# A change to a kernel

A Trainium2 kernel in Tile. Each change is traced through the code before it is run; then its result is given, and at the end why.

## The inputs

From the reference program:

~~~python
D_MODEL = 4096
BATCH = 1
SEQ = 128
DEPTH = 1
DEC_BATCH = 1
DEC_SEQ = 256
PAST_LEN = 128
GRID_W = 64
MIX_WIDTH = D_MODEL
RET_DK = 256
RET_DV = 256
RET_HEADS = D_MODEL // 512
RET_WIDTH = RET_HEADS * RET_DV
GDN_DK = 128
GDN_DV = 128
GDN_HEADS = D_MODEL // 256
GDN_WIDTH = GDN_HEADS * GDN_DV
CONV_K = 5
CHUNK = 64
ROPE_BASE = 10000.0
EPS = 1e-6
PROJ_SIZES = (RET_HEADS * RET_DK, RET_HEADS * RET_DK, RET_WIDTH, RET_WIDTH,
              GDN_HEADS * GDN_DK * 2 + GDN_WIDTH, GDN_WIDTH,
              GDN_HEADS, GDN_HEADS, GDN_HEADS, GDN_HEADS)
PROJ_DIM = sum(PROJ_SIZES)
kernel_name = "hybrid_retention_gdn_diffusion_step"
_first_inputs = setup_inputs
_narrow_inputs = setup_inputs
~~~

The reference program's inputs, by name, type and shape:

~~~text
x_prompt: float32 [1, 128, 4096]
x_sample: float32 [1, 256, 4096]
state_ret_fwd: float32 [1, 1, 8, 256, 256]
state_ret_bwd: float32 [1, 1, 8, 256, 256]
state_gdn_fwd: float32 [1, 1, 16, 128, 128]
state_gdn_bwd: float32 [1, 1, 16, 128, 128]
c: float32 [1, 4096]
c_ctx: float32 [4096]
w_ada: float32 [1, 4096, 12288]
b_ada: float32 [1, 12288]
norm_w: float32 [1, 4096]
w_in: float32 [1, 4096, 16448]
ret_decay_fwd: float32 [1, 8]
ret_decay_bwd: float32 [1, 8]
conv_w: float32 [1, 5, 6144]
gdn_a_log_fwd: float32 [1, 16]
gdn_a_log_bwd: float32 [1, 16]
gdn_dt_bias_fwd: float32 [1, 16]
gdn_dt_bias_bwd: float32 [1, 16]
gdn_norm_w: float32 [1, 128]
w_out: float32 [1, 4096, 4096]
final_norm_w: float32 [4096]
~~~

## The kernel

This version passes the check below. Parts that the changes do not touch are left out, as marked.

~~~python
from contextlib import ExitStack
import concourse.bass as bass
import concourse.tile as tile
from concourse import mybir
from concourse._compat import with_exitstack
F32 = mybir.dt.float32
F32R = mybir.dt.float32r
AF = mybir.ActivationFunctionType
ALU = mybir.AluOpType
AX = mybir.AxisListType
PSUM = bass.MemoryType.PSUM
DRAM = bass.MemoryType.DRAM
D = 4096
NK = 32
T = 384
EPS = 1e-6
NEG = -1e30
C_ID, C_TF, C_TB, C_NF, C_NB, C_ONE, C_SEL = 0, 128, 256, 384, 512, 640, 768
C_N = 770
R_ROPE, R_D, R_T = 0, 512, 896
R_N = 902
SEGS = ((0, 128), (128, 384))
SIZES = (2, 2, 2, 2, 4, 4, 4, 4, 4, 4)
LENT = (9, 13, 17, 21)
FIRST = (0, 1, 2, 3) + LENT
STAGES = (tuple((g, 0, 2) for g in FIRST),
          tuple((g, 2, 4) for g in FIRST),
          tuple((g, 4, 6) for g in FIRST),
          tuple((g, 6, 8) for g in FIRST) + ((25, 0, 8), (29, 0, 8)),
          tuple((g, 8, 12) for g in (0, 1) + LENT) + ((28, 0, 8),),
          ((0, 12, 16), (1, 12, 16), (20, 0, 16), (16, 0, 8)),
          ((0, 16, 20), (1, 16, 20), (8, 0, 20), (12, 0, 8)),
          ((0, 20, 24), (1, 20, 24), (24, 0, 24)),
          ((0, 24, 28), (1, 24, 28), (15, 0, 24)))
TAIL = 8
ADA_RING = 5
RAW_LIVE = 8
SLOT = 1000.0
PRE = 5
RING = 5
RAW_RING = 4
PACE = 1.4
CG = 166e3
CR = 45e3
COST = {"gates": 35e3, "gdn": CG, "ret": CR}
FMIN = 0.5
FLOOR = 600.0
GATE = 1500
FMAX = 1.0
MARGIN = 1200.0
MIN_SLOT = 500.0
AHEAD = 5
LAST = 10
XLEAD = 4
LEAD = 3
GATE_W = 384
GATE_END = 10
WAIT1 = 5000
WAIT2 = 8000
@with_exitstack
def hybrid_step(ctx: ExitStack, tc: tile.TileContext, x_prompt, x_sample, state_ret_fwd, state_ret_bwd,
                state_gdn_fwd, state_gdn_bwd, c, c_ctx, w_ada, b_ada, norm_w, w_in, ret_decay_fwd,
                ret_decay_bwd, conv_w, gdn_a_log_fwd, gdn_a_log_bwd, gdn_dt_bias_fwd, gdn_dt_bias_bwd,
                gdn_norm_w, w_out, final_norm_w, consts, rconsts, y_prompt, y_sample, new_ret_fwd,
                new_ret_bwd, new_gdn_fwd, new_gdn_bwd):
    nc = tc.nc
    V, A, G, PE, SP = nc.vector, nc.scalar, nc.gpsimd, nc.tensor, nc.sync
    ctx.enter_context(tc.manual_schedule())
    x_unit = [x_prompt[0], x_sample[0, 0:128], x_sample[0, 128:256]]
    y_unit = [y_prompt[0], y_sample[0, 0:128], y_sample[0, 128:256]]
    w_ada, w_in, w_out = w_ada[0], w_in[0], w_out[0]
    s_ret = (state_ret_fwd[0, 0], state_ret_bwd[0, 0])
    s_gdn = (state_gdn_fwd[0, 0], state_gdn_bwd[0, 0])
    n_ret = (new_ret_fwd[0, 0], new_ret_bwd[0, 0])
    n_gdn = (new_gdn_fwd[0, 0], new_gdn_bwd[0, 0])
    const = ctx.enter_context(tc.tile_pool(name="const", bufs=1))
    upool = ctx.enter_context(tc.tile_pool(name="upool", bufs=1))
    wpool = ctx.enter_context(tc.tile_pool(name="wpool", bufs=2))
    dpool = ctx.enter_context(tc.tile_pool(name="dpool", bufs=1, space=DRAM))
    ps_main = ctx.enter_context(tc.tile_pool(name="ps_main", bufs=1, space=PSUM))
    uh, ul = [None] * (NK // 2), [None] * (NK // 2)
    def pair(part, m, dtype=F32R):
        return upool.tile([128, 2, T], dtype, tag=f"{part}{m}", name=f"{part}{m}")
    def high(k):
        return uh[k // 2][:, k % 2]
    def low(k):
        return ul[k // 2][:, k % 2]
    ident = const.tile([128, 128], F32, name="ident")
    half_c = const.tile([128, 2, 12], F32, name="half_c")
    ones = const.tile([128, 32], F32, name="ones")
    cst = const.tile([128, 2 * NK + 32], F32, name="cst")
    mid_ctx = ExitStack()
    mid = mid_ctx.enter_context(tc.tile_pool(name="mid", bufs=1))
    rawp = mid_ctx.enter_context(tc.tile_pool(name="rawp", bufs=1))
    neg = mid.tile([128, 2, 128], F32, name="neg")
    cw = mid.tile([128, 240], F32, name="cw")
    gnw = mid.tile([128, 1], F32, name="gnw")
    rcon = mid.tile([128, R_N], F32, name="rcon")
    gt_beta = mid.tile([128, 2, 16, 3], F32, name="gt_beta")
    gt_ngc = mid.tile([128, 2, 16, 3], F32, name="gt_ngc")
    gt_eg = mid.tile([128, 2, 16, 3], F32, name="gt_eg")
    gt_neg = mid.tile([128, 2, 16, 3], F32, name="gt_neg")
    gt_egt = mid.tile([128, 2, 16, 3], F32, name="gt_egt")
    gt_ket = mid.tile([128, 2, 16, 3], F32, name="gt_ket")
    lgam = mid.tile([128, 2, 8], F32, name="lgam")
    rq_dec = mid.tile([128, 2, 2, 8], F32, name="rq_dec")
    rk_dec = mid.tile([128, 2, 8], F32, name="rk_dec")
    G.memset(ones, 1.0)
    G.memset(half_c[:, 0], -0.5)
    G.memset(half_c[:, 1], 0.5)
    def power(out, x, plus):
        n = 1
        for v in x.shape[1:]:
            n *= v
        e = half_c[:, plus, 0:n]
        if len(x.shape) == 3:
            e = e.rearrange("p (a b) -> p a b", a=x.shape[1])
        elif len(x.shape) == 4:
            e = e.rearrange("p (a b c) -> p a b c", a=x.shape[1], b=x.shape[2])
        G.tensor_tensor(out, x, e, op=ALU.pow)
    d_part = dpool.tile([32, 128, 4 * T], F32, name="d_part")
    d_gc = dpool.tile([96, 128], F32, name="d_gc")
    d_m = [dpool.tile([48, 1024], F32, name=f"d_m{i}") for i in range(2)]
    d_x = [dpool.tile([48, 1024], F32, name=f"d_x{i}") for i in range(2)]
    d_mix = [dpool.tile([128, T], F32, name=f"d_mix{i}") for i in range(NK)]
    d_gate = dpool.tile([2, D], F32, name="d_gate")
    bg_list = []
    urgent = []
    clock = {"next": 0.0, "now": 0.0}
    left, due = {}, {}
    def pace(tag, ns):
        base = -ns if ns and ns < 0 else (SLOT if ns is None else max(MIN_SLOT, PACE * ns))
        if tag[0] not in COST:
            return base
        left[tag] = left.get(tag, COST[tag[0]]) - base
        if ns and ns < 0:
            return base
        kind, p = tag
        rem, end = max(left[tag], base), tag
        if kind != "gdn" and p < 7:
            rem, end = rem + COST["gdn"], ("gdn", p + 1)
        return max(FLOOR, base * min(FMAX, max(FMIN, (due[end] - clock["now"] - MARGIN) / rem)))
    def bg_step():
        while urgent:
            try:
                return pace(("urgent", 0), next(urgent[0]))
            except StopIteration:
                urgent.pop(0)
        while bg_list:
            tag, job = bg_list[0]
            try:
                return pace(tag, next(job))
            except StopIteration:
                bg_list.pop(0)
        return SLOT
    def bg_drain(tag=None):
        while bg_list and (tag is None or any(t == tag for t, _ in bg_list)):
            bg_step()
    def slot(ns):
        clock["now"] += ns
        clock["next"] -= ns
        if clock["next"] <= 0:
            clock["next"] = max(clock["next"], -SLOT) + bg_step()
    oc = {}
    def load_piece(src, chunks, k0, nk, ring=None):
        shape = [128, nk, len(chunks), chunks[0][1]]
        if ring:
            raw = ring(shape)
        else:
            raw = wpool.tile(shape, F32, tag="raw", name="raw", bufs=RAW_RING)
        for i, (c0, cn) in enumerate(chunks):
            SP.dma_start(out=raw[:, :, i, :],
                         in_=src[k0 * 128:(k0 + nk) * 128, c0:c0 + cn].rearrange("(k p) n -> p k n", p=128))
        return raw
    later = []
    def split_tile(raw, shape, place=None):
        if place:
            h, lo = place
        else:
            h = wpool.tile(shape, F32R, tag="wh", name="wh", bufs=RING)
            lo = wpool.tile(shape, F32R, tag="wl", name="wl", bufs=RING)
        A.copy(h, raw)
        V.tensor_tensor(lo, raw, h.bitcast(F32), op=ALU.subtract)
        if later:
            later.pop(0)()
        return h, lo
    class Gemm:
        slots = 1920.0
        def __init__(self, kind, src, chunks, ks, done, pre=None, rows=None):
            self.kind, self.src, self.chunks, self.done, self.pre = kind, src, chunks, done, pre
            self.ks = ks
            self.rows = rows or (lambda k: k)
            self.ps = self.ps_alloc = self.raw = None
            self.batch, self.lend = 2, None
            self.hold = []
            self.pieces = [(self, i) for i in range(len(ks))]
        def prepare(self, i):
            if i % 2 == 0:
                self.raw = load_piece(self.src, self.chunks, self.rows(self.ks[i]), min(2, len(self.ks) - i))
            return split_tile(self.raw[:, i % 2], [128, 2, 256], self.lend and self.lend(i))
        def compute(self, i, hl):
            if self.ps is None:
                if self.ps_alloc:
                    self.ps = [self.ps_alloc(n) for n in range(3)]
                else:
                    if self.kind == "T":
                        while urgent:
                            bg_step()
                    shape, m = ([128, T], 4) if self.kind == "T" else ([128, 512], 3)
                    self.ps = [ps_main.tile(shape, F32, tag=f"mm{n}", name=f"mm{n}") for n in range(m)]
            if self.pre and i + PRE >= len(self.ks):
                self.pre()
                self.pre = None
            self.hold.append((i, hl))
            end = len(self.ks) - 1
            if i < end and (i == 0 or i > end - self.batch):
                return 1 if self.lend and self.lend(i) else 0
            for n, ps in enumerate(self.ps):
                for m, (h, lo) in self.hold:
                    k = self.ks[m]
                    st, sp = m == 0, m == end
                    if self.kind == "T":
                        wh = h[:, n // 2, (n % 2) * 128:(n % 2) * 128 + 128]
                        wl = lo[:, n // 2, (n % 2) * 128:(n % 2) * 128 + 128]
                        PE.matmul(ps, wh, high(k), start=st, stop=False)
                        PE.matmul(ps, wh, low(k), start=False, stop=False)
                        PE.matmul(ps, wl, high(k), start=False, stop=sp)
                        slot(3 * 160)
                    else:
                        a, b = high(k)[:, n * 128:n * 128 + 128], low(k)[:, n * 128:n * 128 + 128]
                        PE.matmul(ps, a, h, start=st, stop=False)
                        PE.matmul(ps, a, lo, start=False, stop=False)
                        PE.matmul(ps, b, h, start=False, stop=sp)
                        slot(3 * 213)
                if i == end:
                    self.done(n, ps)
            n = len([m for m, _ in self.hold if m == i or not (self.lend and self.lend(m))])
            self.hold = []
            return n
    class Gates:
        slots = 0.0
        def __init__(self, done):
            self.done = done
            self.ps = None
            self.pieces = [(self, i) for i in range(0, NK, 8)]
        def prepare(self, i):
            raw = load_piece(w_in, [(16384, 64)], i, 8)
            return split_tile(raw[:, :, 0], [128, 8, 64])
        def compute(self, i, hl):
            h, lo = hl
            if self.ps is None:
                self.ps = ps_main.tile([64, T], F32, tag="mm3", name="gps")
            for j in range(8):
                k = i + j
                PE.matmul(self.ps, h[:, j], high(k), start=(k == 0), stop=False)
                PE.matmul(self.ps, h[:, j], low(k), start=False, stop=False)
                PE.matmul(self.ps, lo[:, j], high(k), start=False, stop=(k == NK - 1))
            if i + 8 == NK:
                self.done(self.ps)
            return 1
    class Ada:
        slots = 450.0
        def __init__(self, c0, width, ps_alloc, done, ring):
            self.c0, self.width, self.ps_alloc, self.done, self.ring = c0, width, ps_alloc, done, ring
            self.ps = None
            self.pieces = [(self, i) for i in range(0, width // 256 * NK, 4)]
        def prepare(self, i):
            return load_piece(w_ada, [(self.c0 + 256 * (i // NK), 256)], i % NK, 4, self.ring)
        def compute(self, i, raw):
            if self.ps is None:
                self.ps = self.ps_alloc()
            cs = slice(256 * (i // NK), 256 * (i // NK) + 256)
            for q in range(4):
                k = i % NK + q
                PE.matmul(self.ps[32 * q:32 * q + 32, cs], cst[:, 2 * k:2 * k + 32], raw[:, q, 0],
                          start=(k < 4), stop=(k >= NK - 4), tile_position=(0, 32 * q))
            slot(450)
            if i + 4 == self.width // 256 * NK:
                self.done(self.ps)
            return 1
    class GateSum:
        slots = 0.0
        def __init__(self, c0, width):
            self.c0, self.width = c0, width
            self.pieces = [(self, i) for i in range(0, NK, 2)]
        def prepare(self, i):
            raw = load_piece(w_ada, [(2 * D + self.c0, self.width)], i, 2)
            if i == 0:
                tag = (lambda v: f"ga{v}") if oc else (lambda v: "gsb")
                self.acc = [(oc["sb"] if oc else mx).tile([128, T], F32, tag=tag(v), name="gacc", bufs=2)
                            for v in range(2)]
            def add(q):
                for v, acc in enumerate(self.acc):
                    a, w = acc[:, 0:self.width], cst[:, 2 * (i + q) + v:2 * (i + q) + v + 1]
                    if i + q == 0:
                        V.tensor_scalar(a, raw[:, q, 0], scalar1=w, scalar2=None, op0=ALU.mult)
                    else:
                        V.scalar_tensor_tensor(out=a, in0=raw[:, q, 0], scalar=w, in1=a, op0=ALU.mult, op1=ALU.add)
            while later:
                later.pop(0)()
            add(0)
            if i + 2 < NK:
                later.append(lambda: add(1))
            else:
                add(1)
        def compute(self, i, hl):
            if i + 2 == NK:
                urgent.append(self.fin())
            return 1
        def fin(self):
            n, sb = self.width // 2, self.acc[0]
            parts = [(32 * q, q // 2, n * (q % 2)) for q in range(4)]
            yield GATE
            ps = ps_main.tile([128, T // 2], F32, tag="mm3", name="gsum")
            for r, v, o in parts:
                PE.matmul(ps[r:r + 32, 0:n], ones, self.acc[v][:, o:o + n], start=True, stop=True, tile_position=(0, r))
            yield
            for r, v, o in parts:
                c0 = 2 * D + self.c0 + o
                G.dma_start(out=sb[r:r + 32, 0:n], in_=b_ada[0, c0:c0 + n].partition_broadcast(32))
            yield 2000
            V.tensor_tensor(sb[:, 0:n], ps[:, 0:n], sb[:, 0:n], op=ALU.add)
            for r, v, o in parts:
                G.dma_start(out=d_gate[v:v + 1, self.c0 + o:self.c0 + o + n], in_=sb[r:r + 1, 0:n])
            clock["gate"] = self.c0 + self.width
    class Do:
        slots = 0.0
        def __init__(self, fn, wall=False):
            self.fn, self.wall = fn, wall
            self.pieces = [(self, 0)]
        def prepare(self, i):
            return None
        def compute(self, i, hl):
            self.fn()
            return 1
    dues = {}
    def run_pieces(pieces):
        t = 0.0
        for obj, i in pieces:
            if (id(obj), i) in dues:
                due[dues[id(obj), i]] = t
            t += obj.slots
        ready, nxt = {}, 0
        out = {"do": 0, "ada": 0, "w": 0}
        room = {"do": len(pieces), "ada": ADA_RING - 1, "w": RING - 1}
        kind = lambda o: "do" if isinstance(o, (Do, GateSum)) else ("ada" if isinstance(o, Ada) else "w")
        for idx, (obj, i) in enumerate(pieces):
            while nxt < len(pieces) and (nxt <= idx or not getattr(pieces[nxt - 1][0], "wall", False) and out[kind(pieces[nxt][0])] < room[kind(pieces[nxt][0])]):
                o, j = pieces[nxt]
                ready[nxt] = o.prepare(j)
                out[kind(o)] += 1
                nxt += 1
            out[kind(obj)] -= obj.compute(i, ready.pop(idx))
    st_ctx = ExitStack()
    st = st_ctx.enter_context(tc.tile_pool(name="st", bufs=1))
    ps_st = st_ctx.enter_context(tc.tile_pool(name="ps_st", bufs=2, space=PSUM))
    con = st.tile([128, C_N], F32, tag="spill", name="con", bufs=2)
    boot = st.tile([64, 4, 128], F32, tag="spill", name="boot", bufs=2)
    crow = boot[:, 0]
    SP.dma_start(out=con, in_=consts)
    SP.dma_start(out=crow[0:32], in_=c_ctx.rearrange("(k p) -> k p", p=128))
    SP.dma_start(out=crow[32:64], in_=c[0].rearrange("(k p) -> k p", p=128))
    V.tensor_copy(ident, con[:, C_ID:C_ID + 128])
    V.tensor_copy(neg.rearrange("p d s -> p (d s)"), con[:, C_NF:C_NF + 256])
    def psb():
        return ps_st.tile([128, 512], F32, tag="s", name="s")
    ps = psb()
    PE.transpose(ps[:, 0:64], crow, ident[0:64, 0:64])
    G.memset(cst[:, 2 * NK:], 0.0)
    A.activation(cst[:, 0:2 * NK].rearrange("p (k b) -> p b k", b=2), ps[:, 0:64].rearrange("p (b k) -> p b k", b=2), AF.Silu)
    brow, nrow, grow = boot[:, 1], boot[0:32, 2], boot[0:1, 3]
    vrow = st.tile([120, 2, 128], F32, tag="u32", name="vrow", bufs=2)
    G.dma_start(out=brow, in_=b_ada[0, 0:2 * D].rearrange("(k p) -> k p", p=128))
    G.dma_start(out=nrow, in_=norm_w[0].rearrange("(k p) -> k p", p=128))
    G.dma_start(out=grow, in_=gdn_norm_w[0:1, :])
    for i in range(2):
        n0 = 120 * i
        G.dma_start(out=vrow[:, i], in_=conv_w[0].rearrange("t (n p) -> (t n) p", p=128)[n0:n0 + 120])
    bT = st.tile([128, 64], F32, name="bT")
    nT = st.tile([128, 32], F32, name="nT")
    ps = psb()
    PE.transpose(ps[:, 0:64], brow, ident[0:64, 0:64])
    PE.transpose(ps[:, 64:96], nrow, ident[0:32, 0:32])
    PE.transpose(ps[:, 96:97], grow, ident[0:1, 0:1])
    for i in range(2):
        PE.transpose(ps[:, 128 + 120 * i:248 + 120 * i], vrow[:, i], ident[0:120, 0:120])
    V.tensor_copy(bT, ps[:, 0:64])
    V.tensor_copy(nT, ps[:, 64:96])
    V.tensor_copy(gnw, ps[:, 96:97])
    V.tensor_copy(cw, ps[:, 128:368])
    ring = lambda shape: st.tile(shape, F32, tag="adar", name="adar", bufs=ADA_RING)
    sx = st.tile([128, 3, NK // 2], F32, name="sx")
    ss = st.tile([128, 3], F32, name="ssx")
    rx = st.tile([128, 3], F32, name="rx")
    xs = [pair("uh", m, F32).rearrange("p k (n c) -> p k n c", n=3) for m in range(NK // 2)]
    def xload(m):
        for n in range(3):
            xv = xs[m][:, :, n]
            SP.dma_start(out=xv, in_=x_unit[n][:, 256 * m:256 * m + 256].rearrange("p (k c) -> p k c", c=128))
            junk = st.tile([128, 2, 128], F32, tag="u32" if n < 2 else "asb", name="junk", bufs=2)
            if n < 2:
                A.activation(junk, xv, AF.Square, accum_out=sx[:, n, m:m + 1])
            else:
                V.tensor_tensor(junk, xv, xv, op=ALU.mult)
                V.tensor_reduce(sx[:, n, m:m + 1], junk, axis=AX.XY, op=ALU.add)
    def xnorm():
        V.tensor_reduce(ss, sx, axis=AX.X, op=ALU.add)
        V.tensor_scalar(ss, ss, scalar1=1.0 / D, scalar2=EPS, op0=ALU.mult, op1=ALU.add)
        power(rx, ss, 0)
        xscale(0)
        G.dma_start(out=rcon, in_=rconsts)
    shT = st.tile([128, NK, 2], F32, name="shT")
    mT = st.tile([128, NK, 2], F32, name="mT")
    bounds = [sum(SIZES[:i]) for i in range(len(SIZES) + 1)]
    def ada_done(s, which):
        k0, nk = bounds[s], SIZES[s]
        def done(ps):
            sb = st.tile([128, 512], F32, tag="asb", name="asb", bufs=2)
            A.copy(sb[:, 0:128 * nk], ps[:, 0:128 * nk])
            bg_list.append((("u", s), fin(sb)))
            if which:
                bg_list.append((("u", s), uprep(s)))
        def fin(sb):
            yield 1000
            p2 = psb()
            for q in range(nk):
                PE.transpose(p2[:, 128 * q:128 * q + 128], sb[:, 128 * q:128 * q + 128], ident)
            yield
            p2v = p2[:, 0:128 * nk].rearrange("p (q g b) -> p q b g", g=4, b=32)[:, :, 0:2]
            bb = bT[:, 32 * which + k0:32 * which + k0 + nk].unsqueeze(2).to_broadcast([128, nk, 2])
            out = (mT if which else shT)[:, k0:k0 + nk]
            V.tensor_reduce(out, p2v, axis=AX.X, op=ALU.add)
            V.tensor_tensor(out, out, bb, op=ALU.add)
            if which:
                V.scalar_tensor_tensor(out=out, in0=out, scalar=1.0,
                                       in1=nT[:, k0:k0 + nk].unsqueeze(2).to_broadcast([128, nk, 2]),
                                       op0=ALU.add, op1=ALU.mult)
        return done
    def xscale(s):
        for m in range(bounds[s] // 2, bounds[s + 1] // 2):
            for n in range(3):
                V.tensor_scalar(xs[m][:, :, n], xs[m][:, :, n], scalar1=rx[:, n:n + 1], scalar2=None, op0=ALU.mult)
    def uprep(s):
        for m in range(bounds[s] // 2, bounds[s + 1] // 2):
            pk = []
            for j in range(2):
                ps = psb()
                for n in range(3):
                    PE.transpose(ps[:, 128 * n:128 * n + 128], xs[m][:, j, n], ident)
                pk.append(ps)
                yield
            uh[m], ul[m] = pair("uh", m), pair("ul", m)
            for j, ps in enumerate(pk):
                k = 2 * m + j
                u32 = st.tile([128, T], F32, tag="u32", name="u32", bufs=2)
                for b, (s0, s1) in enumerate(SEGS):
                    V.tensor_scalar(u32[:, s0:s1], ps[:, s0:s1], scalar1=mT[:, k, b:b + 1],
                                    scalar2=shT[:, k, b:b + 1], op0=ALU.mult, op1=ALU.add)
                A.copy(high(k), u32)
                V.tensor_tensor(low(k), u32, high(k).bitcast(F32), op=ALU.subtract)
                yield
        if s + 1 < len(SIZES):
            xscale(s + 1)
    groups = []
    for p in range(8):
        groups.append(("T", [(10240 + 256 * p, 256), (8192 + 256 * p, 256)]))
        groups.append(("T", [(12288 + 256 * p, 256), (14336 + 256 * p, 256)]))
        groups.append(("N", [(256 * p, 256), (2048 + 256 * p, 256)]))
        groups.append(("N", [(4096 + 256 * p, 256), (6144 + 256 * p, 256)]))
    rts = [{} for _ in range(16)]
    owner = lambda g: (("gdn", "ret")[g // 2 % 2], g // 4)
    kept = {}
    live = []
    def new_raw(owner):
        while len(live) >= RAW_LIVE:
            bg_drain(live[0])
            assert live[0] != owner
            o = live[0]
            while live and live[0] == o:
                live.pop(0)
        live.append(owner)
        return rawp.tile([128, 768], F32, tag="raw", name="rawt", bufs=RAW_LIVE)
    def part_done(g, first, k1):
        if g >= 4 and g not in LENT:
            return (spill_done(g, groups[g][0]),)
        pre, done = sum_done(g, None if first else "sbuf", False)
        if g in LENT:
            def pre():
                if first:
                    kept[g] = [pair("ul", NK // 2 - 2 * LENT.index(g) - 1 - i, F32).rearrange("p k t -> p (k t)")
                               for i in range(2)]
            if k1 == max(b for st in STAGES for h, _, b in st if h == g):
                add = done
                def done(n, ps):
                    add(n, ps)
                    if n == (3 if groups[g][0] == "T" else 2):
                        for i in range(2):
                            G.dma_start(out=d_part[g][:, 768 * i:768 * i + 768], in_=kept[g][i])
        return done, pre
    def sum_done(g, partial, last):
        kind, own, rt = groups[g][0], owner(g), rts[g // 2]
        def pre():
            if partial != "sbuf":
                kept[g] = [new_raw(own) for _ in range(2)]
            if partial == "dram":
                for i in range(2):
                    G.dma_start(out=kept[g][i], in_=d_part[g][:, 768 * i:768 * i + 768])
        def done(n, ps):
            box = kept[g]
            if kind == "T":
                t = box[n // 2][:, T * (n % 2):T * (n % 2) + T]
                if partial:
                    V.tensor_tensor(t, ps, t, op=ALU.add)
                else:
                    A.copy(t, ps)
            else:
                for i in range(2):
                    t = box[i][:, 256 * n:256 * n + 256]
                    if partial:
                        V.tensor_tensor(t, ps[:, 256 * i:256 * i + 256], t, op=ALU.add)
                    else:
                        (A.copy if i else V.tensor_copy)(t, ps[:, 256 * i:256 * i + 256])
            if last and n == (3 if kind == "T" else 2):
                for i, nm in enumerate("vz" if g % 2 else ("qk" if own[0] == "ret" else "kq")):
                    rt[nm] = box[i]
                if g % 2 == 0:
                    bg_list.append((own, gdn(own[1], rt) if own[0] == "gdn" else ret(own[1], rt)))
        return pre, done
    def spill_done(g, kind):
        box = {}
        def done(n, ps):
            if n == 0:
                box["t"] = st.tile([128, 4 * T], F32, tag="spill", name="spill", bufs=2)
            t = box["t"]
            if kind == "T":
                (A.copy if n % 2 else V.tensor_copy)(t[:, T * n:T * n + T], ps)
            else:
                for i in range(2):
                    o = 768 * i + 256 * n
                    (A.copy if i else V.tensor_copy)(t[:, o:o + 256], ps[:, 256 * i:256 * i + 256])
            if n == (3 if kind == "T" else 2):
                G.dma_start(out=d_part[g], in_=t)
        return done
    def interleave(a, b):
        out = []
        ia = ib = 0
        while ia < len(a) or ib < len(b):
            if ib >= len(b) or (ia < len(a) and ia * len(b) <= ib * len(a)):
                out.append(a[ia])
                ia += 1
            else:
                out.append(b[ib])
                ib += 1
        return out
    def ada_units(ada):
        return [ada[i:i + 2] for i in range(0, len(ada), 2)]
    def flat(units):
        return [p for u in units for p in (u if isinstance(u, list) else [u])]
    def ada_pieces(s):
        ps = [Ada(128 * bounds[s] + D * w, 128 * SIZES[s], lambda: ps_st.tile([128, 512], F32, tag="ada", name="ada"),
                  ada_done(s, w), ring) for w in range(2)]
        return ps[0].pieces + ps[1].pieces
    xl = []
    for m in range(NK // 2):
        xl += Do(lambda m=m: xload(m)).pieces
    xl += Do(xnorm).pieces
    pieces = xl[:XLEAD] + interleave(ada_pieces(0), xl[XLEAD:])
    ahead = ada_pieces(1)
    reached = {}
    for s, segs in enumerate(STAGES):
        gp = []
        for g, k0, k1 in segs:
            gp += Gemm(groups[g][0], w_in, groups[g][1], list(range(k0, k1)), *part_done(g, k0 == 0, k1)).pieces
            reached[g] = k1
        tail = min(TAIL, len(gp) // 2)
        pieces += Do(lambda s=s: bg_drain(("u", s)), s == 0).pieces + flat(interleave(ada_units(ahead), gp[:-tail]))
        ahead = ada_pieces(s + 2) if s + 2 < len(SIZES) else []
        n = len(ahead) * tail // len(gp)
        n -= n % 2
        pieces += flat(interleave(gp[-tail:], ada_units(ahead[:n])))
        ahead = ahead[n:]
    def bank():
        return ps_bg.tile([128, 512], F32, tag="bg", name="bg")
    def conv(dst, x, ct):
        w = lambda t: cw[:, 48 * t + ct:48 * t + ct + 1]
        A.activation(dst, x, AF.Copy, scale=w(2))
        for t in (0, 1, 3, 4):
            o = t - 2
            for a, b in SEGS:
                lo, hi = max(a, a - o), min(b, b - o)
                V.scalar_tensor_tensor(out=dst[:, lo:hi], in0=x[:, lo + o:hi + o], scalar=w(t),
                                       in1=dst[:, lo:hi], op0=ALU.mult, op1=ALU.add)
            yield 650
    def softplus(x, y, s, ac):
        V.tensor_scalar(y, x, scalar1=-1.0, scalar2=None, op0=ALU.mult)
        V.tensor_tensor(y, y, x, op=ALU.min)
        A.activation(y, y, AF.Exp)
        yield 500
        V.tensor_scalar(s, y, scalar1=2.0, scalar2=None, op0=ALU.add)
        V.reciprocal(s, s)
        yield 1200
        V.tensor_tensor(s, s, y, op=ALU.mult)
        V.tensor_tensor(y, s, s, op=ALU.mult)
        V.tensor_scalar(ac, y, scalar1=2.0 / 17.0, scalar2=2.0 / 15.0, op0=ALU.mult, op1=ALU.add)
        yield 900
        for m in (13, 11, 9, 7, 5, 3, 1):
            V.tensor_tensor(ac, ac, y, op=ALU.mult)
            V.tensor_scalar(ac, ac, scalar1=2.0 / m, scalar2=None, op0=ALU.add)
            yield 600
        V.tensor_tensor(ac, ac, s, op=ALU.mult)
        V.tensor_scalar(x, x, scalar1=0.0, scalar2=None, op0=ALU.max)
        V.tensor_tensor(x, x, ac, op=ALU.add)
        yield 900
    def gates(graw):
        sh = [128, 2, 16, 3]
        gall = mx.tile([128, 4, 96], F32, tag="S", name="gall", bufs=2)
        ga, t1, t2, t3 = (gall[:, i].rearrange("p (d h n) -> p d h n", d=2, h=16) for i in range(4))
        con = mx.tile([128, 3, 128], F32, tag="acc", name="con2", bufs=2)
        par = mx.tile([128, 5, 16], F32, tag="d15", name="par", bufs=2)
        G.dma_start(out=con[:, 0:2], in_=consts[:, C_TF:C_TF + 256].rearrange("p (a b) -> p a b", a=2))
        G.dma_start(out=con[:, 2], in_=consts[:, C_ONE:C_ONE + 128])
        for d, (a, b, r) in enumerate(((gdn_dt_bias_fwd, gdn_a_log_fwd, ret_decay_fwd),
                                       (gdn_dt_bias_bwd, gdn_a_log_bwd, ret_decay_bwd))):
# ... lines 624 to 661 left out
        gT = mx.tile([96, 128], F32, tag="d15", name="gT", bufs=2)
# ... lines 663 to 679 left out
    def u3(ap):
        return ap.rearrange("p (n t) -> p n t", n=3)
    def gdn(p, rt):
        own = ("gdn", p)
        kT = rt["k"].rearrange("p (i t) -> p i t", i=2)
        qT = rt["q"].rearrange("p (i t) -> p i t", i=2)
        heads = (2 * p, 2 * p + 1)
        gr = []
        S = []
        for i, h in enumerate(heads):
            t = mx.tile([128, 2, T], F32, tag="gr", name="gr", bufs=2)
            G.dma_start(out=t, in_=d_gc.rearrange("(d h n) t -> h d (n t)", d=2, h=16)[h].partition_broadcast(128))
            gr.append(t)
            t = mx.tile([128, 2, 2, 128], F32, tag="S", name="S", bufs=2)
# ... lines 694 to 696 left out
        for x, base in ((kT, 16), (qT, 0)):
            acc = [mx.tile([128, T], F32, tag="acc", name="acc", bufs=2) for _ in range(2)]
# ... lines 699 to 704 left out
        ss = mx.tile([128, 2, 2, 3], F32, tag="ss", name="ss")
        rs = mx.tile([128, 2, 2, 3], F32, tag="rs", name="rs")
        nk = mx.tile([128, 2, 3], F32, tag="nk", name="nk")
        r2 = mx.tile([128, 2, 3], F32, tag="r2", name="r2")
        nb = mx.tile([128, 2, 2, 3], F32, tag="nb", name="nb")
        br = mx.tile([128, 2, 2, 3], F32, tag="br", name="br")
        kts = mx.tile([128, 2, 2, 3], F32, tag="kts", name="kts")
        cq = mx.tile([128, 2, 3], F32, tag="cq", name="cq")
# ... lines 713 to 740 left out
        for i in range(2):
            t = mx.tile([128, 4, 128], F32, tag="kt", name="kt", bufs=2)
# ... lines 743 to 750 left out
        U = mx.tile([128, 2, 6, 128], F32, tag="U", name="U")
# ... lines 752 to 772 left out
        dd = mx.tile([128, 12, 32], F32, tag="d15", name="dd", bufs=2)
# ... lines 774 to 783 left out
        M = mx.tile([128, 32, 32], F32, tag="M", name="M")
        G.dma_start(out=M[0:48].rearrange("p i j -> p (i j)"), in_=dm)
        yield
        tmp = mx.tile([128, 1024], F32, tag="tmp", name="tmp")
# ... lines 788 to 822 left out
        P1 = mx.tile([128, 6, 32], F32, tag="d15", name="P1", bufs=2)
# ... lines 824 to 855 left out
        P2 = mx.tile([128, 6, 64], F32, tag="d15", name="P2", bufs=2)
# ... lines 857 to 868 left out
        yield
        while "v" not in rt:
            yield
        vT = rt["v"].rearrange("p (i t) -> p i t", i=2)
        zT = rt["z"].rearrange("p (i t) -> p i t", i=2)
        acc = [mx.tile([128, T], F32, tag="acc", name="acc", bufs=2) for _ in range(2)]
# ... lines 875 to 892 left out
        wk = [mx.tile([128, 8, 128], F32, tag=tg, name="wk") for tg in ("M", "tmp")]
# ... lines 894 to 910 left out
        def vnew(units):
            pp = []
            for i in range(2):
                ps = bank()
                for j, (d, n, src) in enumerate(units):
                    PE.matmul(ps[:, 128 * j:128 * j + 128], U[:, d, 3 * i + n], vn[i][:, 0] if src is None else xx[i][:, src],
                              start=True, stop=True)
                pp.append(ps)
# ... lines 919 to 956 left out
        for i, h in enumerate(heads):
            o = mx.tile([128, 3, 128], F32, tag="d15", name="o", bufs=2)
# ... lines 959 to 968 left out
        c2 = mx.tile([128, 2, 3], F32, tag="c2", name="c2")
# ... lines 970 to 987 left out
    def ret(h, rt):
        q, k = (rt[x].rearrange("p (n c) -> p n c", n=3) for x in "qk")
        S = mx.tile([128, 2, 2, 256], F32, tag="M", name="Sr")
        for d in range(2):
            G.dma_start(out=S[:, :, d], in_=s_ret[d][h].rearrange("(a p) v -> p a v", p=128))
        W = mx.tile([128, 1536], F32, tag="U", name="Wr")
        PT, Dm = W[:, 0:640], W[:, 640:1024]
        dif, Db = rcon[:, R_D:R_D + 384], W[:, 1024:1408]
        V.tensor_scalar(Dm, dif, scalar1=0.0, scalar2=lgam[:, 0, h:h + 1], op0=ALU.max, op1=ALU.mult)
        V.tensor_scalar(Db, dif, scalar1=0.0, scalar2=lgam[:, 1, h:h + 1], op0=ALU.min, op1=ALU.mult)
        yield 600
# ... lines 999 to 1003 left out
        for x in (q, k):
# ... lines 1005 to 1007 left out
            t = mx.tile([128, 4, 2, 2, 64], F32, tag="tmp", name="rt")
# ... lines 1009 to 1019 left out
        for nm, x in (("q", q), ("k", k)):
            t = mx.tile([128, 2, T], F32, tag="gr", name="qkT", bufs=2)
# ... lines 1022 to 1028 left out
        kd = mx.tile([128, 2, 256], F32, tag="kt", name="kd", bufs=2)
# ... lines 1030 to 1046 left out
        for n in (1, 2):
# ... lines 1048 to 1051 left out
            yield
        while "v" not in rt:
            yield
        v, gz = (rt[x].rearrange("p (n c) -> p n c", n=3) for x in "vz")
# ... lines 1056 to 1063 left out
        o = [mx.tile([128, 2, 256], F32, tag="S", name="o_r", bufs=2) for _ in range(2)]
# ... lines 1065 to 1072 left out
        ss = mx.tile([128, 3], F32, tag="ss", name="ssr")
# ... lines 1074 to 1078 left out
        so = mx.tile([128, 2, 2, 256], F32, tag="tmp", name="so_r")
# ... lines 1080 to 1099 left out
    def gates_done(ps):
        graw = mx.tile([64, T], F32, tag="acc", name="graw", bufs=2)
        V.tensor_copy(graw, ps)
        bg_list.append((("gates", -1), gates(graw)))
    mx = ps_bg = x64 = None
    mx_ctx = ExitStack()
    def open_mixers():
        nonlocal mx, ps_bg, x64
        bg_drain()
        st_ctx.close()
        mx = mx_ctx.enter_context(tc.tile_pool(name="mx", bufs=1))
        ps_bg = mx_ctx.enter_context(tc.tile_pool(name="ps_bg", bufs=4, space=PSUM))
        x64 = [mx.tile([128, 6, 64], F32, name=f"x64_{d}") for d in range(2)]
        G.memset(x64[0][0:32, :, 32:64], 0.0)
        G.memset(x64[1][96:128, :, 0:32], 0.0)
    pieces += Do(open_mixers).pieces + Gates(gates_done).pieces
    gate_sums = [GateSum(c0, min(GATE_W, D - c0)).pieces for c0 in range(0, D, GATE_W)]
    for p in range(8):
        gp = []
        for g in range(4 * p, 4 * p + 4):
# ... lines 1120 to 1122 left out
            gm = Gemm(kind, w_in, chunks, list(range(k0, NK)), done, pre)
            if g % 4 == 0 and g:
                dues[id(gm), max(0, len(gm.pieces) - PRE)] = ("gdn", g // 4 - 1)
            gp += gm.pieces
        if p:
# ... lines 1128 to 1131 left out
    def mix_load(j):
        bg_drain(("ret" if j // 2 % 2 else "gdn", j // 4))
        while urgent:
            bg_step()
        mixl[j] = mx.tile([128, T], F32, tag="gsb", name="mixl", bufs=2)
        G.dma_start(out=mixl[j], in_=d_mix[rowk[j]])
    def mix_put(j):
        A.copy(high(j), mixl[j])
        V.tensor_tensor(low(j), mixl[j], high(j).bitcast(F32), op=ALU.subtract)
    def open_out():
        bg_drain()
        mx_ctx.close()
        mid_ctx.close()
        oc["sb"] = ctx.enter_context(tc.tile_pool(name="op", bufs=1))
        oc["ps"] = ctx.enter_context(tc.tile_pool(name="ps_out", bufs=1, space=PSUM))
        oc["hw"] = oc["sb"].tile([128, 3, D], F32, name="hw")
        oc["sq"] = oc["sb"].tile([128, 3, 8], F32, name="sq")
        oc["rstd"] = oc["sb"].tile([128, 3], F32, name="rstd")
    def final(n):
        hw, r = oc["hw"], oc["rstd"][:, n:n + 1]
        V.tensor_reduce(r, oc["sq"][:, n], axis=AX.X, op=ALU.add)
        V.tensor_scalar(r, r, scalar1=1.0 / D, scalar2=EPS, op0=ALU.mult, op1=ALU.add)
        power(r, r, 0)
# ... lines 1155 to 1164 left out
    def out_done(c0):
        box = {}
        cs = slice(c0, c0 + 512)
        def pre():
            if not oc:
                open_out()
            bg_drain(("out", c0 - 512))
            op = oc["sb"]
            assert clock["gate"] >= c0 + 512
            box["x"] = op.tile([128, 3, 512], F32, tag="xo", name="xo", bufs=1)
            box["g"] = op.tile([128, 2, 512], F32, tag="go", name="go")
            box["w"] = op.tile([128, 512], F32, tag="wo", name="wo")
# ... lines 1177 to 1180 left out
        def done(n, ps):
            bg_list.append((("out", c0), rest(n, ps)))
        def rest(n, ps):
            yield
            t = oc["sb"].tile([128, 512], F32, tag="to", name="to", bufs=3)
            V.tensor_tensor(t, ps, box["g"][:, min(n, 1)], op=ALU.mult)
            yield
            V.tensor_tensor(t, t, box["x"][:, n], op=ALU.add)
            yield
            V.tensor_tensor(oc["hw"][:, n, cs], t, box["w"], op=ALU.mult)
            A.activation(t, t, AF.Square, accum_out=oc["sq"][:, n, c0 // 512:c0 // 512 + 1])
            yield
            if c0 + 512 == D:
                yield from final(n)
        return pre, done
    def place(i):
        m = i - NK + LAST
        return m >= 0 and [t[m].rearrange("p k t -> p (k t)")[:, 0:512].rearrange("p (a b) -> p a b", a=2)
                           for t in (uh, ul)]
    behind = []
    for i in range(8):
# ... lines 1202 to 1204 left out
        if i % 2:
            gm.ps_alloc = lambda n: oc["ps"].tile([128, 512], F32, tag=f"o{n}", name=f"o{n}")
        if i == 7:
            gm.batch, gm.lend = LAST, place
        if i == 0:
            dues[id(gm), 27 - AHEAD] = ("gdn", 7)
            dues[id(gm), 29 - AHEAD] = ("ret", 7)
            seq = pieces[-AHEAD:] + gm.pieces
            del pieces[-AHEAD:]
# ... lines 1214 to 1224 left out
_INS = ["x_prompt", "x_sample", "state_ret_fwd", "state_ret_bwd", "state_gdn_fwd", "state_gdn_bwd", "c", "c_ctx",
        "w_ada", "b_ada", "norm_w", "w_in", "ret_decay_fwd", "ret_decay_bwd", "conv_w", "gdn_a_log_fwd",
        "gdn_a_log_bwd", "gdn_dt_bias_fwd", "gdn_dt_bias_bwd", "gdn_norm_w", "w_out", "final_norm_w"]
_OUTS = [(1, 128, 4096), (1, 256, 4096), (1, 1, 8, 256, 256), (1, 1, 8, 256, 256), (1, 1, 16, 128, 128),
# ... lines 1229 to 1247 left out
def kernel(**inputs):
# ... lines 1249 to 1257 left out
    for name, a in named:
        arrays[f"in_{name}_dram"] = a
        args.append(nc.dram_tensor(f"in_{name}_dram", a.shape, _mybir.dt.from_np(a.dtype), kind="ExternalInput").ap())
    for i, shape in enumerate(_OUTS):
        args.append(nc.dram_tensor(f"out_{i}_dram", shape, F32, kind="ExternalOutput").ap())
# ... lines 1263 to 1267 left out
~~~

## The check

Each version is built for the chip and then run in the instruction-level simulator with its race detector on. The run must end, and the outputs must be finite and agree with the reference within bounds. A version can fail by a data race, a semaphore race, a deadlock, NaN or inf, wrong values, a read of memory that it has not written, or a refusal by the build. The simulator fills memory that was never written with NaN and refuses most reads of bytes that still belong to an earlier tile. Tile gives a tile its slot at its first write; tiles of one tag take their slots in the order in which the code first writes them, while other ready work may be reordered; a deadlock over slots is found when the kernel is built.

## Change 1, to the kernel above

~~~diff
--- before.py
+++ after.py
@@ -39,14 +39,17 @@
 PRE = 5
 RING = 5
 RAW_RING = 4
-PACE = 1.4
-CG = 166e3
-CR = 45e3
-COST = {"gates": 35e3, "gdn": CG, "ret": CR}
+PACE = 1.0
+CG = 130e3
+CR = 28e3
+SPLIT = 690.0
+STEP = 300.0
+BACKLOG = 1500.0
+COST = {"gates": 26e3, "gdn": CG, "ret": CR}
 FMIN = 0.5
 FLOOR = 600.0
 GATE = 1500
-FMAX = 1.0
+FMAX = 2.0
 MARGIN = 1200.0
 MIN_SLOT = 500.0
 AHEAD = 5
@@ -126,7 +129,9 @@
     d_gate = dpool.tile([2, D], F32, name="d_gate")
     bg_list = []
     urgent = []
-    clock = {"next": 0.0, "now": 0.0}
+    clock = {"next": 0.0, "now": 0.0, "dve": 0.0}
+    def dve(ns):
+        clock["dve"] = max(clock["dve"], clock["now"]) + ns
     left, due = {}, {}
     def pace(tag, ns):
         base = -ns if ns and ns < 0 else (SLOT if ns is None else max(MIN_SLOT, PACE * ns))
@@ -143,13 +148,17 @@
     def bg_step():
         while urgent:
             try:
-                return pace(("urgent", 0), next(urgent[0]))
+                ns = next(urgent[0])
+                dve(STEP)
+                return pace(("urgent", 0), ns)
             except StopIteration:
                 urgent.pop(0)
         while bg_list:
             tag, job = bg_list[0]
             try:
-                return pace(tag, next(job))
+                ns = next(job)
+                dve(STEP if ns is None or ns < 0 else ns)
+                return pace(tag, ns)
             except StopIteration:
                 bg_list.pop(0)
         return SLOT
@@ -159,7 +168,7 @@
     def slot(ns):
         clock["now"] += ns
         clock["next"] -= ns
-        if clock["next"] <= 0:
+        if clock["next"] <= 0 and clock["dve"] - clock["now"] < BACKLOG:
             clock["next"] = max(clock["next"], -SLOT) + bg_step()
     oc = {}
     def load_piece(src, chunks, k0, nk, ring=None):
@@ -181,6 +190,7 @@
             lo = wpool.tile(shape, F32R, tag="wl", name="wl", bufs=RING)
         A.copy(h, raw)
         V.tensor_tensor(lo, raw, h.bitcast(F32), op=ALU.subtract)
+        dve(SPLIT)
         if later:
             later.pop(0)()
         return h, lo
@@ -286,11 +296,14 @@
         def prepare(self, i):
             raw = load_piece(w_ada, [(2 * D + self.c0, self.width)], i, 2)
             if i == 0:
+                while urgent and not oc:
+                    bg_step()
                 tag = (lambda v: f"ga{v}") if oc else (lambda v: "gsb")
                 self.acc = [(oc["sb"] if oc else mx).tile([128, T], F32, tag=tag(v), name="gacc", bufs=2)
                             for v in range(2)]
             def add(q):
                 for v, acc in enumerate(self.acc):
+                    dve(1.5 * self.width)
                     a, w = acc[:, 0:self.width], cst[:, 2 * (i + q) + v:2 * (i + q) + v + 1]
                     if i + q == 0:
                         V.tensor_scalar(a, raw[:, q, 0], scalar1=w, scalar2=None, op0=ALU.mult)
@@ -511,6 +524,7 @@
                 t = box[n // 2][:, T * (n % 2):T * (n % 2) + T]
                 if partial:
                     V.tensor_tensor(t, ps, t, op=ALU.add)
+                    dve(SPLIT)
                 else:
                     A.copy(t, ps)
             else:
~~~

### Trace

1. The diff in order.
 - Constants: `PACE` 1.4→1.0, `CG`/`CR`/gates cost lowered, `FMAX` 1.0→2.0; new `SPLIT`, `STEP`, `BACKLOG`. Python numbers only.
 - `clock["dve"]` and `dve(ns)`: a build-time estimate.
 - `bg_step`: stores the yielded `ns`, calls `dve`, then `pace`.
 - `slot`: steps only if `clock["dve"] - clock["now"] < BACKLOG`.
 - `split_tile`: `dve(SPLIT)`.
 - `GateSum.prepare`: at `i == 0`, drains `urgent` while `oc` is empty, before the `gsb` tiles.
 - `add`: `dve(1.5 * self.width)`; `sum_done` T path: `dve(SPLIT)`.
 No tile, shape, index, tag or bank is altered. What moves is the point in the instruction stream at which background generators emit.

2. Do the names resolve? `dve` is defined before `bg_step`, `split_tile`, `GateSum` and `sum_done`, all in the same function. `clock` has the key "dve" from its literal. `pace` gets the same `ns` as before; `-ns if ns and ns < 0` still works. In `bg_step`, `dve(STEP if ns is None or ns < 0 else ns)` tests None first. In the urgent branch only `STEP` is added. `StopIteration` comes from `next`, still inside the `try`. Nothing breaks in Python.

3. Can values, races or NaN arise? No compute instruction is added or removed, and Tile derives waits from tile accesses in the order emitted. Within each generator the order is unchanged, and `bg_list` is still FIFO. So the class at risk is order: a tile's reader emitted after a write that needs its slot (deadlock), or a consumer emitted before its producer.

4. Consumers before producers. `high(k)` of stage s needs `uprep(s)`; `Do(lambda s=s: bg_drain(("u", s)), s == 0)` forces it whatever the pace. `mix_load` begins with `bg_drain(("ret" if j // 2 % 2 else "gdn", j // 4))`, so `d_mix` is written in program order before its load. `open_mixers` and `open_out` both call `bg_drain()`. `bg_drain` calls `bg_step` directly, so the backlog test cannot stop it. This closes on forced drains.

5. Can a forced drain spin for ever at `while "v" not in rt: yield`? A lagging job makes drains commoner. `new_raw` drains `live[0]` when 8 tiles are live. One owner holds 2 groups × 2 = 4, so two owners fill the ring, and a third owner's `pre` drains the first. Groups run as gdn kq, gdn vz, ret qk, ret vz; by the third owner's first group the first owner's vz group has run `done`, which sets `rt["v"]`. The head of `bg_list` is no later than that owner, so the drain ends. `assert live[0] != owner` holds too: the requester is two owners later.

6. `gsb`, two slots, shared by `gacc` and `mixl`. `fin` of one GateSum reads both `acc` tiles. If the next GateSum wrote its `acc` before `fin` was emitted, the `V.tensor_scalar` would wait on a slot whose last reader sits later on the same VectorE queue: deadlock. The backlog gate makes a late `fin` likelier. The added `while urgent and not oc: bg_step()` emits all of a pending `fin` first; `mix_load` has its own `while urgent`. After `oc`, tags `ga0` and `ga1` have two slots each, so one pending `fin` leaves a free pair.

7. Does that new drain emit `gsum` into `mm3` in the middle of a T group? A T group holds `mm3` until its `done(3, ps)`, and a matmul waiting for it would block TensorE, whose matmuls run in program order. At a T group's start, `while urgent: bg_step()` leaves nothing pending, so only a GateSum ending inside a T group could expose it. The piece order is set by the left-out lines 1128 to 1131 and does not change. A `fin` queued inside a T group would also have been stepped by `slot` there under the old pace, except near the group's end. The printed lines show no new exposure, though the placement cannot be read.

8. `asb`, two slots, in the boot stages: `ada_done` writes `sb` with `A.copy` at once, while `fin(sb)`, its reader, waits in `bg_list`. A third `asb` write before the first `fin` is emitted would hold ACT ahead of the later `wh` copies, and would hang if matmuls that need those copies were emitted before `fin`'s transposes. Stage 0: `gp` has 16 pieces, `tail` = 8, `ahead` for s=2 has 16 pieces, so n = 8 and its first half ends in stage 0's tail, a third `asb` after the two of s=1. Is `fin` of s=1, w=0 emitted by then?

9. Numbers for step 8. After the stage 0 drain (up to about 3800 of `dve`) and two splits (1380), the estimate leads by up to about 5200. By the end of the first half of ada(1), two 2-piece T gemms add 2×3840 and eight Ada pieces 8×450 to "now", 11280, against 4×690 = 2760 of new splits. The lead is gone; `fin` steps soon after it is queued, and about 19000 ns more pass before the third `asb`. Closed for stage 0.

10. Stage 1 is tighter, since T adds now cost 4×690 as well: 4140 per T gemm against 3840 plus about 900 of Ada. The lead falls by about 600 per T gemm and by about 3360 per N gemm (groups 2 and 3, no `dve` in the N path). From about 6000: g0 and g1 leave 4800, g2 about 1440, so a step fires; g3 lowers it again, so the second step of `fin` (s=2, w=0) is emitted around g3. The third `asb` (s=3, w=0) comes near the end of the tail, after most of groups 9, 13, 17 and 21. The margin is several gemms. Stage 2 repeats this with more Ada time, 16 tail pieces.
 In stage 3, n = 32×8//32 = 8 of 32 pieces, so no half ends early.

11. Later starvation: GateSum adds 4×576 = 2304 per full piece; even if the gate stayed shut through a p loop, the drains of steps 4 to 6 emit the jobs. `assert clock["gate"] >= c0 + 512` for c0 = 3584 needs the last `fin` done. In the output phase each gemm piece costs 690 against 1917, which lowers the lead, and `urgent` is served first. Where its pieces stand is left out.

12. Weighing. No data, bank, shape or space fault is visible; each tile is still read after its writer in program order. The only plausible failure is a slot deadlock caused by delayed emission. The riskiest place is `gsb` under a late `fin`, closed by `while urgent and not oc: bg_step()`; next is the third `asb` in stage 1, closed by the arithmetic of step 10. The forecast is a pass, with the residue on a deadlock found at the build.

Verdict before the run: it passes the check (chance of passing: 75 in 100).

### Result

The version passed the check. It also gave the right result on a Trainium2 chip.

## Why change 1 passed

A near version deadlocked:

~~~text
DeadlockException: Deadlock detected!
Tile wh_18073 (needed by I-18075, InstTensorCopy from kernel.py::191) is waiting for a slot of tag 'wh' (without tag= or offset=, a tile's tag is its name) of pool 'wpool' (bufs=5); all of that tag's slots are held by wh_17962, wh_17975, wh_18006, wh_18010, wh_18067.
Tile gacc_18017 (needed by I-18019, InstTensorScalarPtr from kernel.py::307) is waiting for a slot of tag 'gsb' of pool 'mx' (bufs=2); all of that tag's slots are held by gacc_15535, gacc_18016.
[cut]
~~~

From that version to this one:

~~~diff
--- before.py
+++ after.py
@@ -297,4 +297,6 @@
             raw = load_piece(w_ada, [(2 * D + self.c0, self.width)], i, 2)
             if i == 0:
+                while urgent and not oc:
+                    bg_step()
                 tag = (lambda v: f"ga{v}") if oc else (lambda v: "gsb")
                 self.acc = [(oc["sb"] if oc else mx).tile([128, T], F32, tag=tag(v), name="gacc", bufs=2)
~~~

The place most easily broken is the two-slot tag `gsb`. A new `GateSum` writes its first `acc` tiles while the previous one's `fin` is still a queued generator. The diff makes that likelier: `slot` now steps only if `clock["dve"] - clock["now"] < BACKLOG`, so `fin` can be emitted late.

The near version differs only by lacking `while urgent and not oc:` / `bg_step()`. Its message shows `gacc_18017` waiting, with `gacc_15535` and `gacc_18016` holding both slots. One old tile was free and one was not. Likely `fin` had emitted its matmuls, the last use of `acc[1]`, but not `V.tensor_tensor(sb[:, 0:n], ...)` and the `d_gate` DMAs, which still need `acc[0]` (`sb`). The new `V.tensor_scalar` stood ahead of that add on VectorE and waited for a slot that only later work frees. Of the five held `wh` tiles only `wh_18067` is numbered after the two new `gacc` tiles, so only its `lo` subtraction can stand behind that write; why the other four are still held cannot be read from the cut message.

The added line emits the whole pending `fin` first. After `oc`, `ga0` and `ga1` have two slots each. Before this change no backlog test could hold `urgent` back, which likely protected the old kernel. The rule (a slot at first write, same-tag order, deadlock found at the build) comes from the check's description and the message. The chip run also gave the right result.

The trace in hindsight. Step 6 decided it: it found the `gsb` risk and the line that closes it.

Three details are false. Step 6 says a slot "whose last reader sits later on the same VectorE queue": the last reader of `acc[0]` is the `G.dma_start` into `d_gate`, fed by the later VectorE add, and that of `acc[1]` is the matmul. Step 9's 11280 counts g1 too early: `interleave` puts its second piece, which emits its matmuls, after the last Ada unit of the first half. By then 3840 + 3600 = 7440 has passed, and since at most six splits (4140) have been prepared, a lead of at most about 500 is left, still below `BACKLOG`. Step 9's "about 19000 ns more pass": before the third `asb` come g1 (3840), g2 and g3 (4×1917), eight Ada pieces (3600), then three T gemms and eight Ada pieces of the tail (3×3840 + 3600), about 30200. The conclusion stands.

Step 7 rests partly on left-out placement and a guess about the old pace; the pass settles that no `mm3` deadlock arises, likewise `asb` in steps 8 to 10. Step 11's output-phase placement was also unseen.

To carry over. When a change delays when queued generators emit, check each tag with few slots: where a same-tag first write needs the old tile's slot, every pending reader of that tile that would otherwise queue behind that write, directly or through another engine's work, must be emitted first, or a forced drain must stand there.
